# A change to a kernel

A Trainium2 kernel in Tile. Each change is traced through the code before it is run; then its result is given, and at the end why.

## The inputs

From the reference program:

~~~python
D_MODEL = 2048
BATCH = 1
SEQ = 256
DEPTH = 1
HEAD_DIM = 128
SB_HEADS = 6
SB_BLOCK = 128
DIL_GROUPS = ((128, 1), (512, 4), (2048, 16))
DIL_HEADS_PER_GROUP = 2
DIL_HEADS = DIL_HEADS_PER_GROUP * len(DIL_GROUPS)
GLA_HEADS = 4
GLA_DK = 128
GLA_DV = 256
GLA_GATE_RANK = 16
GLA_GATE_TAU = 16.0
GLA_CHUNK = 64
N_BRANCH = 3
D_FF = -(-8 * D_MODEL // (3 * 256)) * 256
N_MOD = 6
EPS = 1e-6
SB_W = SB_HEADS * HEAD_DIM
DIL_W = DIL_HEADS * HEAD_DIM
DIL_OUT_W = DIL_HEADS_PER_GROUP * HEAD_DIM
GLA_QK_W = GLA_HEADS * GLA_DK
GLA_V_W = GLA_HEADS * GLA_DV
IN_SPLITS = (SB_W, SB_W, SB_W, DIL_W, DIL_W, DIL_W, GLA_QK_W, GLA_QK_W, GLA_V_W, GLA_V_W, GLA_GATE_RANK, N_BRANCH * D_MODEL)
IN_WIDTH = sum(IN_SPLITS)
kernel_name = "hybrid_sb_dilated_gla_adaln_block"
_drawn_inputs = setup_inputs
def setup_inputs(seed: int = 0) -> dict:
    key = jax.random.key(seed)
    ks = jax.random.split(key, 20)
    L, D = DEPTH, D_MODEL
    def normal(k, shape, scale):
        return jax.random.normal(k, shape, jnp.float32) * scale
    return {
        "x": normal(ks[0], (BATCH, SEQ, D), 1.0),
        "c": normal(ks[1], (BATCH, D), 1.0),
        "w_ada": normal(ks[2], (L, D, N_MOD * D), 0.5 * D ** -0.5),
        "b_ada": normal(ks[3], (L, N_MOD * D), 0.02),
        "norm1_gain": 1.0 + normal(ks[4], (L, D), 0.02),
        "norm2_gain": 1.0 + normal(ks[5], (L, D), 0.02),
        "w_in": normal(ks[6], (L, D, IN_WIDTH), D ** -0.5),
        "sb_q_gain": 1.0 + normal(ks[7], (L, HEAD_DIM), 0.02),
        "sb_k_gain": 1.0 + normal(ks[8], (L, HEAD_DIM), 0.02),
        "dil_q_gain": 1.0 + normal(ks[9], (L, HEAD_DIM), 0.02),
        "dil_k_gain": 1.0 + normal(ks[10], (L, HEAD_DIM), 0.02),
        "w_gla_a": normal(ks[11], (L, GLA_GATE_RANK, GLA_QK_W), GLA_GATE_RANK ** -0.5),
        "b_gla_a": normal(ks[12], (L, GLA_QK_W), 0.02),
        "gla_out_gain": 1.0 + normal(ks[13], (L, GLA_DV), 0.02),
        "w_br_sb": normal(ks[14], (L, SB_W, D), SB_W ** -0.5),
        "w_br_dil": normal(ks[15], (L, DIL_OUT_W, D), DIL_OUT_W ** -0.5),
        "w_br_gla": normal(ks[16], (L, GLA_V_W, D), GLA_V_W ** -0.5),
        "w_out": normal(ks[17], (L, D, D), D ** -0.5),
        "w_ffn_in": normal(ks[18], (L, D, 2 * D_FF), D ** -0.5),
        "w_ffn_out": normal(ks[19], (L, D_FF, D), D_FF ** -0.5),
    }
def setup_inputs(seed=0):
    import zlib
    import numpy as np
    out = dict(_drawn_inputs(seed))
    spreads = {}
    factors = {'norm1_gain': 8.0,
     'norm2_gain': 8.0,
     'sb_q_gain': 28.673,
     'sb_k_gain': 30.827,
     'dil_q_gain': 8.0,
     'dil_k_gain': 8.0,
     'w_gla_a': 2.965,
     'b_gla_a': 41.957,
     'gla_out_gain': 8.0}
    for name, (base, spread) in spreads.items():
        noise = np.random.default_rng([zlib.crc32(name.encode()), seed]).standard_normal(out[name].shape)
        drawn = base * np.exp(spread * noise) if base else spread * noise
        out[name] = __import__('jax').numpy.asarray(drawn.astype(out[name].dtype))
    for name, factor in factors.items():
        out[name] = (out[name] * factor).astype(out[name].dtype)
    return out
~~~

## The kernel

This version passes the check below. Parts that the changes do not touch are left out, as marked.

~~~python
from contextlib import ExitStack, contextmanager, nullcontext
import numpy as np
import concourse.bass as bass
import concourse.tile as tile
from concourse import mybir
from concourse.masks import make_identity
from concourse._compat import with_exitstack
F32 = mybir.dt.float32
F32R = mybir.dt.float32r
U8 = mybir.dt.uint8
AF = mybir.ActivationFunctionType
ALU = mybir.AluOpType
AX = mybir.AxisListType
P = 128
T = 256
NT = T // P
D = 2048
KC = D // P
DFF = 5632
NB = 512
EPS = 1e-6
COL_A = 7680
COL_G = 7696
N_SB = 6
N_DIL = 6
N_GLA = 4
SEG_SHIFT1, SEG_SCALE1, SEG_GATE1, SEG_SHIFT2, SEG_SCALE2, SEG_GATE2 = range(6)
RATE_IN, RATE_MID, RATE_FFN = 0.8, 0.6, 0.4
DEFER = 4
AHEAD = 4000
WARM = (22, 43, 10, 3)
FIN = 13
GROUPS = ((0, 3), (3, 7), (7, 11), (11, 16))
PIECES = ((0, 3), (3, 4), (7, 4), (11, 2), (13, 3))
GLA_LEVELS = (1, 2, 4, 8, 16, 32, 64)
NFF = 11
RANK = 16
ROW_N1, ROW_N2, ROW_SBQ, ROW_SBK, ROW_DILQ, ROW_DILK, ROW_GB, ROW_GG = 16, 32, 48, 49, 50, 51, 52, 56
def shape_constants():
# ... lines 40 to 46 left out
    for window, dil in ((128, 1), (512, 4), (2048, 16)):
        ok = (delta >= 0) & (delta % dil == 0) & (delta <= window)
        dist.append(np.where(ok, delta, 1e30).astype(np.float32))
    dist = np.stack(dist, axis=1)
    masks = []
    for lv in GLA_LEVELS:
        seg = (i[:, None] // (2 * lv)) == (i[None, :] // (2 * lv))
        masks.append(seg & ((i[:, None] // lv) % 2 == 0) & ((i[None, :] // lv) % 2 == 1))
    masks.append(i[:, None] == i[None, :])
    masks = np.stack(masks, axis=1).astype(np.float32)
    return {"k_low": low, "k_causal": causal, "k_dist": dist, "k_lvl": masks}
@with_exitstack
def trunk(ctx: ExitStack, tc: tile.TileContext, I, out):
    nc = tc.nc
    const = ctx.enter_context(tc.tile_pool(name="const", bufs=1))
    slot = ctx.enter_context(tc.tile_pool(name="slot", bufs=1))
    wp = ctx.enter_context(tc.tile_pool(name="wp", bufs=4))
    sp = ctx.enter_context(tc.tile_pool(name="sp", bufs=3))
    psa = ctx.enter_context(tc.tile_pool(name="psa", bufs=4, space=bass.MemoryType.PSUM))
    psm = ctx.enter_context(tc.tile_pool(name="psm", bufs=4, space=bass.MemoryType.PSUM))
    far = ctx.enter_context(tc.tile_pool(name="far", bufs=1, space=bass.MemoryType.DRAM))
    uid = [0]
    def nm(base):
        uid[0] += 1
        return f"{base}_{uid[0]}"
    def S(tag, shape, dtype=F32):
        return slot.tile(shape, dtype, tag=tag, name=nm(tag))
    def small(shape, dtype=F32, bufs=8):
        return sp.tile(shape, dtype, tag="tiny", name=nm("tiny"), bufs=bufs)
    def scr(shape, dtype=F32):
        return sp.tile(shape, dtype, tag="scr", name=nm("scr"))
    def acc_bank(shape=None):
        return psa.tile(shape or [P, NB], F32, tag="acc", name=nm("acc"))
    def misc_bank(shape):
        return psm.tile(shape, F32, tag="misc", name=nm("misc"))
    @contextmanager
    def prio(offset=AHEAD):
        with tc.high_priority(offset=offset):
            start = tc.cur_priority
            yield
            n = tc.cur_priority - start
        tc.cur_priority += n
    state = {"rate": 0.0}
    bg = []
    after = []
    later = []
    def tick(n):
        state["due"] = state.get("due", 0.0) + n
        while state["due"] >= 1.0:
            state["due"] -= 1.0
            for work in (bg, after):
                if work and next(work[0], "end") == "end":
                    work.pop(0)
    def flush():
        while bg or after:
            tick(1)
    def load_weights(src, k0, k1, b, w=NB, spare=(), ahead=True):
        parts = []
        step = (2 * NB) // w
        with prio() if ahead else nullcontext():
            for ka in range(k0, k1, step):
                n = min(step, k1 - ka)
                raw = raw_tile(src, ka, b, n)
                i = len(spare) - (k1 - ka)
                if i >= 0:
                    hi = S(spare[i], [P, step, w], F32R)
                    lo = S(spare[i + 1], [P, step, w], F32R)
                else:
                    hi, lo = halves_room()
                with tc.issue_after(state["casts_after"]) if "casts_after" in state else nullcontext():
                    halve(hi[:, :n, :], lo[:, :n, :], raw[:, :n, :])
                parts += [(hi[:, i, :], lo[:, i, :]) for i in range(n)]
        return parts
    rooms = {"extra": (), "n": 0}
    def raw_tile(src, ka, b, n=2):
        i = rooms["n"] % (4 + len(rooms["extra"]))
        rooms["n"] += 1
        if i < 4:
            raw = wp.tile([P, 2, NB], F32, tag="raw", name=nm("raw"))
        else:
            raw = S(rooms["extra"][i - 4], [P, 2, NB])
        nc.sync.dma_start(raw[:, :n, :], src[b][:, ka : ka + n, :])
        return raw
    def halves_room():
        return [wp.tile([P, 2, NB], F32R, tag=tag, name=nm(tag), bufs=4) for tag in ("whi", "wlo")]
    def halve(hi, lo, raw):
        nc.scalar.copy(hi, raw)
        state["split"] = nc.vector.tensor_tensor(lo, raw, hi.bitcast(F32), op=ALU.subtract)
    def mm3(ps, lh, ll, rh, rl, start, stop, seeded=False):
        nc.tensor.matmul(ps, lh, rh, start=start, stop=False, skip_group_check=seeded)
        nc.tensor.matmul(ps, lh, rl, start=False, stop=False, skip_group_check=seeded)
        state["mm"] = nc.tensor.matmul(ps, ll, rh, start=False, stop=stop, skip_group_check=seeded)
    def block(pss, act, src, k0, k1, b, base=0, w=None, tiles=range(NT), go_on=False, more=False, seeded=False):
        if w is None:
            w = load_weights(src, k0, k1, b)
        for k in range(k0, k1):
            if (k - k0) % 2 == 0 and tiles[-1] == NT - 1:
                tick(state["rate"])
            if k - k0 == DEFER and later:
                with tc.issue_after(state["mm"].ins), prio():
                    later.pop()()
            wh, wl = w[k - k0]
            for t in tiles:
                h, l = act(base + k, t)
                mm3(pss[t], h, l, wh, wl, k == k0 and not go_on, k == k1 - 1 and not more, seeded)
    def split_from_psum(hi, lo, ps):
        nc.scalar.copy(hi, ps)
        nc.vector.tensor_tensor(lo, ps, hi.bitcast(F32), op=ALU.subtract)
    ident = const.tile([P, P], F32, name="ident")
    make_identity(nc, ident)
    made = next(i for i in reversed(nc.cur_bb.bb.instructions) if i.engine == mybir.EngineType.Pool)
    eps_c = const.tile([P, 3], F32, name="eps_c")
    nc.vector.memset(eps_c[:, 2:3], 1.0)
    ones_r = const.tile([P, P], F32R, name="ones_r")
    nc.vector.tensor_copy(ones_r, eps_c[:, 2:3].to_broadcast([P, P]))
    ones = ones_r.bitcast(F32)
    nc.vector.memset(eps_c[:, 0:1], EPS)
    nc.vector.memset(eps_c[:, 1:2], 1.5)
    nc.scalar.preload_act_table_set("natural_log_exp_and_others")
    first = prio(40000)
    first.__enter__()
    def by_chunk(name):
        return I[name].rearrange("o (k p) -> (o k) p", p=P)
    crow = S("H7", [P, P])
    nc.sync.dma_start(crow[0:KC, :], by_chunk("c"))
    c_ps = misc_bank([P, KC])
    c_turn = nc.tensor.transpose(c_ps, crow[:KC, :], ident[:KC, :KC])
    csil = const.tile([P, KC], F32, name="csil")
    ctmp = small([P, KC])
    nc.scalar.activation(ctmp, c_ps, AF.Exp, scale=-1.0)
    nc.vector.tensor_scalar(ctmp, ctmp, 1.0, None, op0=ALU.add)
    nc.vector.reciprocal(ctmp, ctmp)
    nc.vector.tensor_mul(csil, ctmp, c_ps)
    first.__exit__(None, None, None)
    rows = S("H6", [P, P])
    brow = S("H5", [P, P])
    vec = const.tile([P, 58], F32, name="vec")
    bada = const.tile([P, 96], F32, name="bada")
    def load_vectors():
        nc.sync.dma_start(rows[16:32, :], by_chunk("norm1_gain"))
        nc.sync.dma_start(brow[0:96, :], by_chunk("b_ada"))
        nc.sync.dma_start(rows[32:48, :], by_chunk("norm2_gain"))
        with tc.issue_after(made):
            for r, name in (
                (ROW_SBQ, "sb_q_gain"),
# ... lines 192 to 199 left out
    def turn_vectors():
        cols_ps = misc_bank([P, 64])
        nc.tensor.transpose(cols_ps[:, :58], rows[:58, :], ident[:58, :58])
        nc.scalar.copy(vec, cols_ps[:, :58])
        bada_ps = misc_bank([P, 96])
        state["row_turn"] = nc.tensor.transpose(bada_ps, brow[:96, :], ident[:96, :96])
        nc.scalar.copy(bada, bada_ps)
    def rsqrt_parts(ss, inv_n, shape):
        v = small(shape)
        nc.vector.tensor_scalar(v, ss, inv_n, EPS, op0=ALU.mult, op1=ALU.add)
        y = small(shape)
        nc.scalar.activation(y, v, AF.Ln)
        nc.scalar.activation(y, y, AF.Exp, scale=-0.5)
        z = small(shape)
        nc.vector.scalar_tensor_tensor(z, y, y, v, op0=ALU.mult, op1=ALU.mult)
        nc.vector.tensor_scalar(z, z, -0.5, 1.5, op0=ALU.mult, op1=ALU.add)
        return y, z
    def rsqrt(ss, inv_n, shape):
        v = small(shape)
        nc.vector.tensor_scalar(v, ss, inv_n, EPS, op0=ALU.mult, op1=ALU.add)
        y = small(shape)
        nc.scalar.activation(y, v, AF.Ln)
        nc.scalar.activation(y, y, AF.Exp, scale=-0.5)
        z = small(shape)
        nc.vector.tensor_mul(z, y, y)
        nc.vector.tensor_mul(z, z, v)
        nc.vector.tensor_scalar(z, z, -0.5, 1.5, op0=ALU.mult, op1=ALU.add)
        nc.vector.tensor_mul(y, y, z)
        return y
    w_ada = I["ada_rest"]
    def ada_mac(acc, raw, k):
        c = csil[:, k : k + 1]
        if k == 0:
            nc.vector.tensor_scalar(acc, raw, c, None, op0=ALU.mult)
        else:
            nc.vector.scalar_tensor_tensor(acc, raw, c, acc, op0=ALU.mult, op1=ALU.add)
    ADA_TAGS = ("T4", "T5", "OS0", "OS1", "OS2", "OD")
    mod1 = const.tile([P, 2, KC], F32, name="mod1")
    def ada_group(k0, k1, tags=ADA_TAGS, between=None):
# ... lines 239 to 242 left out
        for i in range(pieces):
# ... lines 244 to 247 left out
            for k in range(KC):
                with prio():
                    raw = S(tags[count % len(tags)], [P, 2, w])
                    nc.sync.dma_start(raw, I[f"ada_{a}_{m}"][k])
                    with tc.issue_after(state["macs_after"]) if "macs_after" in state else nullcontext():
                        ada_mac(acc, raw, k)
                count += 1
                if k < KC - 1:
                    yield
            if between is not None:
                between()
            with prio():
                c = slice(a - k0, a - k0 + m)
                sums = small([P, 2, m])
# ... lines 262 to 267 left out
    def column_sum(ps, acc):
        return nc.tensor.matmul(ps, acc, ones[:, 0:1], start=True, stop=True)
    def turned_sums(dst, acc, behind=None):
        n = dst.shape[1]
        ps = misc_bank([P, n, P])
        for i in range(n):
            with tc.issue_after(behind) if behind is not None else nullcontext():
                nc.tensor.transpose(ps[:, i, :], acc[:, i * P : (i + 1) * P], ident)
        nc.vector.reduce_sum(dst, ps, axis=AX.X)
    def finish_columns(ps, dst, seg, k0, gain_row=None):
        n = dst.shape[1]
        o = seg * KC + k0
        nc.vector.tensor_tensor(dst, ps, bada[:, o : o + n], op=ALU.add)
        if gain_row is not None:
            g = vec[:, gain_row + k0 : gain_row + k0 + n]
            state["finish"] = nc.vector.scalar_tensor_tensor(dst, dst, 1.0, g, op0=ALU.add, op1=ALU.mult)
    ring = {"tags": ("AR0", "AR1"), "n": 0}
    def araw(shape, dtype=F32):
        ring["n"] += 1
        return S(ring["tags"][ring["n"] % len(ring["tags"])], shape, dtype)
    macs = []
    def mac():
        acc, j, k, raw, done = macs.pop(0)
        with tc.issue_after(state["split"].ins):
            ada_mac(acc[j], raw, k)
        if done is not None:
            after.append(done)
    def ada_segment_steps(acc, seg, done):
        for k in range(KC):
            for j in range(2):
                while len(macs) >= len(ring["tags"]):
                    mac()
                raw = araw([P, 2 * NB])
                c0 = (seg - 2) * D + j * 2 * NB
                with prio():
                    nc.sync.dma_start(raw, w_ada[k * P : (k + 1) * P, c0 : c0 + 2 * NB])
                macs.append((acc, j, k, raw, done if (k, j) == (KC - 1, 1) else None))
                yield
    def last_macs():
        while macs:
            mac()
            yield
    xT = [S(f"T{j}", [P, 4, T]) for j in range(4)]
    xin = [S(f"A{9 + j}", [P, 2, NB]) for j in range(4)]
    def load_x():
        for t in range(NT):
            for hf in range(2):
                nc.sync.dma_start(
                    xin[2 * t + hf].rearrange("p a b -> p (a b)"),
                    I["x"][t * P : (t + 1) * P, hf * 2 * NB : (hf + 1) * 2 * NB],
                )
    def norm1():
# ... lines 320 to 335 left out
        act(z, z, AF.Identity, bias=eps_c[:, 1:2], scale=-0.5)
        diag = S("H3", [P, NT, P])
        for t in range(NT):
            act(col(r, t), col(y, t), AF.Copy, scale=col(z, t))
            act(diag[:, t, :], ident, AF.Copy, scale=col(r, t))
        for j in range(4):
            for t in range(NT):
                ps = misc_bank([P, 4, P])
                for i in range(4):
                    xs = xin[2 * t + j // 2][:, j % 2, i * P : (i + 1) * P]
                    state["turn"] = nc.tensor.matmul(ps[:, i, :], xs, diag[:, t, :], start=True, stop=True)
                state["turned"] = nc.scalar.copy(xT[j][:, :, t * P : (t + 1) * P], ps)
    def keep_warm(n):
        ps = acc_bank()
        for _ in range(n):
            state["warm"] = nc.tensor.matmul(ps, ones_r, wide, start=True, stop=True)
    wide = S("H2", [P, NB], F32R)
    nc.vector.tensor_copy(wide, ones[:, 0:1].to_broadcast([P, NB]))
    hT = ([S(f"H{j}", [P, 4, T], F32R) for j in range(4)], [S(f"H{4 + j}", [P, 4, T], F32R) for j in range(4)])
    def make_h(k, sh, sc, early=False):
        src = xT[k // 4][:, k % 4, :]
        hf = scr([P, T])
        hi = hT[0][k // 4][:, k % 4, :]
        done = nc.scalar.activation(hi, src, AF.Identity, bias=sh, scale=sc)
        state.setdefault("h_first", done)
        state["h_hi"] = done
        if early:
            nc.vector.tensor_scalar(hf, src, sc, sh, op0=ALU.mult, op1=ALU.add)
        else:
            nc.scalar.activation(hf, src, AF.Identity, bias=sh, scale=sc)
        state["h_lo"] = nc.vector.tensor_tensor(hT[1][k // 4][:, k % 4, :], hf, hi.bitcast(F32), op=ALU.subtract)
    def h_at(k, t):
        c = slice(t * P, (t + 1) * P)
        return hT[0][k // 4][:, k % 4, c], hT[1][k // 4][:, k % 4, c]
    w_in = I["w_in"]
    A = [None] * 13
# ... lines 372 to 374 left out
    LAST = len(GROUPS) - 1
    def proj_block(g, b, w=None, carry=False):
        k0, k1 = GROUPS[g]
        go_on = bool(carried)
        pss = carried.pop() if go_on else [acc_bank() for _ in range(NT)]
        seeded = g == LAST and not go_on
        if seeded:
            with prio():
                for t in range(NT):
                    nc.scalar.copy(pss[t], A[b][:, t, :])
            go_on = True
        block(pss, h_at, w_in, k0, k1, b, w=w, go_on=go_on, more=carry, seeded=seeded)
        if carry:
            carried.append(pss)
            return
        with prio():
            first = A[b] is None
            if first:
                A[b] = S(f"A{b}", [P, NT, NB])
            for t in range(NT):
                if first or seeded:
                    nc.scalar.copy(A[b][:, t, :], pss[t])
                else:
                    nc.vector.tensor_add(A[b][:, t, :], A[b][:, t, :], pss[t])
    gains = [None] * len(GROUPS)
    def h_group(g):
        k0, k1 = GROUPS[g]
        sh, sc = gains[g]
        for k in range(k0, k1):
            make_h(k, sh[:, k - k0 : k - k0 + 1], sc[:, k - k0 : k - k0 + 1], g == 0)
    early = []
    def first_group():
        k0, n = GROUPS[0]
        w = n * P
        tags = tuple(f"A{j}" for j in range(9)) + ADA_TAGS
        raws = []
        def load(ks):
            for k in ks:
                raw = S(tags[k % len(tags)], [P, 2, w])
                nc.sync.dma_start(raw, I[f"ada_{k0}_{n}"][k])
                raws.append(raw)
        load(range(0, 3))
        early.extend(load_weights(w_in, 0, 2, orders[0][0], ahead=False))
        split = state["split"]
        load_x()
        load(range(3, KC))
        with tc.issue_after(c_turn.ins):
            keep_warm(WARM[0])
        with tc.issue_after(state["warm"].ins):
            turn_vectors()
        with tc.issue_after(state["row_turn"].ins):
            keep_warm(WARM[1])
        norm1()
        with tc.issue_after(state["turn"].ins):
            keep_warm(WARM[2])
        acc = S("ada", [P, 2, w])
        for k in range(KC - 1):
            with tc.issue_after(split.ins) if k > 3 else nullcontext():
                ada_mac(acc, raws[k], k)
        sh, sc = mod1[:, 0, 0:n], mod1[:, 1, 0:n]
        chunk = lambda q: slice(q * P, (q + 1) * P)
        def last_mac(q):
            return ada_mac(acc[:, :, chunk(q)], raws[KC - 1][:, :, chunk(q)], KC - 1)
        last_mac(0)
        last_mac(1)
        behind = state["warm"]
        for q in range(n):
            if q == 0:
                sums = misc_bank([P, 2])
                for j in range(2):
                    with tc.issue_after(behind.ins):
                        behind = column_sum(sums[:, j : j + 1], acc[:, j, chunk(q)])
            else:
                ps = misc_bank([P, 2, P])
                for j in range(2):
                    with tc.issue_after(behind.ins):
                        behind = nc.tensor.transpose(ps[:, j, :], acc[:, j, chunk(q)], ident)
                sums = small([P, 2])
                with tc.issue_after(state["h_lo"].ins):
                    nc.vector.reduce_sum(sums, ps, axis=AX.X)
            finish_columns(sums[:, 0:1], sh[:, q : q + 1], SEG_SHIFT1, q)
            finish_columns(sums[:, 1:2], sc[:, q : q + 1], SEG_SCALE1, q, ROW_N1)
            if q == 0:
                with tc.issue_after(state["finish"].ins):
                    last_mac(2)
            make_h(q, sh[:, q : q + 1], sc[:, q : q + 1], True)
            if q == 0:
                with tc.issue_after(state["h_first"].ins):
                    early.extend(load_weights(w_in, 2, n, orders[0][0], ahead=False))
        with tc.issue_after(behind.ins):
            keep_warm(WARM[3])
        gains[0] = (sh, sc)
    with prio(30000):
        load_vectors()
        first_group()
        state["casts_after"] = state["h_hi"].ins
        state["macs_after"] = state["h_lo"].ins
    qg_sb = const.tile([P, 2], F32, name="qgains")
    rs = P**-0.5
    nc.vector.tensor_scalar(qg_sb[:, 0:1], vec[:, ROW_SBQ : ROW_SBQ + 1], rs, None, op0=ALU.mult)
    nc.vector.tensor_scalar(qg_sb[:, 1:2], vec[:, ROW_DILQ : ROW_DILQ + 1], rs, None, op0=ALU.mult)
    for g in range(len(GROUPS) - 1):
        nxt = ada_group(*GROUPS[g + 1])
        steps = KC * -(-(GROUPS[g + 1][1] - GROUPS[g + 1][0]) // 4)
        done = 0
        for n, b in enumerate(orders[g]):
            while done < (steps * n // (FIN - 1) if g == 0 else steps * (n + 1) // FIN) and next(nxt, "end") != "end":
                done += 1
# ... lines 483 to 504 left out
    def head(c, t):
        return A[c // 4][:, t, (c % 4) * P : (c % 4 + 1) * P]
    def head2(c):
        return A[c // 4][:, :, (c % 4) * P : (c % 4 + 1) * P]
    def heads(b):
        return A[b].rearrange("p t (h d) -> p t h d", d=P)
# ... lines 511 to 513 left out
        places, o = [], 0
# ... lines 515 to 530 left out
    def qk_turn(parts, behind=None):
        for b, h0, h1, gain in parts:
            for h in range(h0, h1, 2):
                ps = misc_bank([P, NT, 2, P])
                for t in range(NT):
                    for i in range(2):
                        with tc.issue_after(behind) if behind is not None else nullcontext():
                            nc.tensor.transpose(ps[:, t, i, :], heads(b)[:, t, h + i, :], ident)
                nc.scalar.activation(heads(b)[:, :, h : h + 2, :], ps, AF.Copy, scale=gain(h))
# ... lines 540 to 546 left out
        hi = [o[:, 0] for o in os_]
        lo = [o[:, 1] for o in os_]
        qk_turn(sb_parts, state["mm"].ins)
        both = causal.unsqueeze(1).to_broadcast([P, 2, P])
        def on_diagonal(x):
            d = x.rearrange("p (b c) -> p b c", c=P)[:, 0:3:2, :]
            nc.vector.tensor_mul(d, d, both)
# ... lines 554 to 583 left out
    def gla():
        hl = S("T6", [P, KC, 2, RANK], F32R)
        raw = scr([P, KC, RANK])
# ... lines 587 to 638 left out
        def at(x, h, t):
            return x[:, h * T + t * P : h * T + (t + 1) * P]
        def scatter_diagonal():
            for t in range(NT):
                ps = misc_bank([P, N_GLA, P])
                for h in range(N_GLA):
                    nc.tensor.matmul(ps[:, h, :], at(kT, h, t), at(qT, h, t), start=True, stop=True)
                nc.vector.copy_predicated(
                    sc_same[:, t * N_GLA : (t + 1) * N_GLA, :],
                    lvl[:, len(GLA_LEVELS), :].unsqueeze(1).to_broadcast([P, N_GLA, P]), ps
                )
# ... lines 650 to 688 left out
        def vh(h, t):
            return A[11 + h // 2][:, t, (h % 2) * T : (h % 2 + 1) * T]
        og = []
        for t in range(NT):
            o = S(f"A{9 + t}", [P, N_GLA, T])
            for h2 in range(2):
# ... lines 695 to 704 left out
                for i in range(2):
                    nc.scalar.activation(o[:, 2 * h2 + i, :], ps[:, i, :], AF.Copy, scale=r[:, i : i + 1])
            og.append(o)
        return og
    dil_q = lambda h: qg_sb[:, 1:2]
    dil_k = lambda h: vec[:, ROW_DILK : ROW_DILK + 1]
    dil_parts = ((4, 2, 4, dil_q), (5, 0, 4, dil_q), (6, 0, 4, dil_k), (7, 0, 2, dil_k))
    def dilated():
        qk_turn(dil_parts, state["mm"].ins)
        prob = [S(f"T{j}", [P, 2, W3]) for j in range(3)]
        mx = const.tile([P, NT, N_DIL], F32, name="dmax")
        sm = const.tile([P, NT, N_DIL], F32, name="dsum")
        spans = ((0, P), (P, W3))
        for h in range(N_DIL):
# ... lines 719 to 725 left out
            nmx = small([P, NT])
            for t, (a, b) in enumerate(spans):
                nc.vector.reduce_max(mx[:, t, h : h + 1], lg[:, a:b], axis=AX.X)
                nc.vector.tensor_scalar(nmx[:, t : t + 1], mx[:, t, h : h + 1], -1.0, None, op0=ALU.mult)
# ... lines 730 to 735 left out
        G = lambda x, g: x[:, :, 2 * g : 2 * g + 2]
# ... lines 737 to 739 left out
        for g in range(3):
            nc.vector.tensor_tensor(G(lse, g), G(lse, g), m2, op=ALU.subtract)
        nc.scalar.activation(lse, lse, AF.Exp)
        den = small([P, NT, 2])
# ... lines 744 to 746 left out
    def mixture_rows(prob, sm, lse, den, spans):
        G = lambda x, g: x[:, :, 2 * g : 2 * g + 2]
        coef = const.tile([P, NT, N_DIL], F32, name="dcoef")
        for g in range(3):
            nc.vector.tensor_mul(G(coef, g), G(sm, g), den)
        nc.vector.reciprocal(coef, coef)
        nc.vector.tensor_mul(coef, coef, lse)
        for h in range(N_DIL):
            p = prob[h // 2][:, h % 2, :]
            for t, (a, b) in enumerate(spans):
                nc.vector.tensor_scalar(p[:, a:b], p[:, a:b], coef[:, t, h : h + 1], None, op0=ALU.mult)
    def mixture(prob):
        oT = S("OD", [P, 2, 2, T], F32R)
        for j in range(2):
            o = misc_bank([P, T])
            for g in range(3):
# ... lines 763 to 766 left out
                for i in range(3):
                    with tc.issue_after(state["mm"].ins):
                        nc.tensor.transpose(pt[:, i * P : (i + 1) * P], p[:, i * P : (i + 1) * P], ident)
                pT = scr([P, W3])
                nc.scalar.copy(pT, pt)
                nc.tensor.matmul(o, head(cv, 0), pT[:, 0:T], start=g == 0, stop=False)
                nc.tensor.matmul(o[:, P:T], head(cv, 1), pT[:, T:W3], start=False, stop=g == 2)
# ... lines 774 to 776 left out
    def columns(seg, acc):
        for _ in range(4):
            yield
        v = const.tile([P, KC], F32, name=nm("mod2"))
        for i in range(0, KC, 4):
            turned_sums(v[:, i : i + 4], acc[:, i * P : (i + 4) * P], state["mm"].ins)
            yield
        finish_columns(v, v, seg, 0, ROW_N2 if seg == SEG_SCALE2 else None)
        mod2[seg] = v
    def rows_of(name, seg, acc):
        quarters = [a[:, c : c + NB] for a in acc for c in (0, NB)]
        for j, q in enumerate(quarters):
            br = scr([1, NB])
            nc.sync.dma_start(br, I["b_ada"][:, seg * D + j * NB : seg * D + (j + 1) * NB])
# ... lines 791 to 794 left out
        for q in quarters:
            ps = misc_bank([P, NB])
            for c in (slice(0, T), slice(T, NB)):
                hl = S("T6", [P, 2, T], F32R)
                hi, lo = hl[:, 0, :], hl[:, 1, :]
                nc.scalar.copy(hi, q[:, c])
                nc.vector.tensor_tensor(lo, q[:, c], hi.bitcast(F32), op=ALU.subtract)
                yield
                yield
                with tc.issue_after(state["mm"].ins):
                    nc.tensor.matmul(ps[:, c], ones_r, hi, start=True, stop=False)
                    nc.tensor.matmul(ps[:, c], ones_r, lo, start=False, stop=True)
            nc.scalar.copy(q, ps)
            yield
        state[name] = quarters
    def halves(acc):
        return [acc[:, : 2 * NB], acc[:, 2 * NB :]]
    def background():
        for seg in (SEG_SHIFT2, SEG_GATE1, SEG_SCALE2):
            if seg == SEG_GATE1:
                acc = [S(f"T{4 + j}", [P, 2 * NB]) for j in range(2)]
                yield from ada_segment_steps(acc, seg, rows_of("gate1", seg, acc))
            else:
                acc = S("ada", [P, D])
                yield from ada_segment_steps(halves(acc), seg, columns(seg, acc))
        yield from last_macs()
    bg.append(background())
    for b in range(0, 3):
        proj_block(LAST, b)
# ... lines 824 to 836 left out
    for j in range(2):
        pss = [acc_bank() for _ in range(NT)]
        block(pss, h_at, w_in, 0, KC, 13 + j)
        r = S(f"A{j}", [P, NT, NB])
        with prio():
            for t in range(NT):
                nc.scalar.copy(r[:, t, :], pss[t])
        rr.append(r)
        if j == 0:
            groups = dilated()
    gtags = (("A2", "A3", "A4"), ("A7", "A8", "T0"))
    gates = {}
    def gate_block(n, br):
        pss = [acc_bank() for _ in range(NT)]
        block(pss, h_at, w_in, 0, KC, 15 + 4 * br + n)
        g = S(gtags[n % 2][br], [P, NT, NB])
        with prio():
            for t in range(NT):
                if n == 0:
                    nc.scalar.copy(g[:, t, :], pss[t])
                else:
                    nc.scalar.activation(g[:, t, :], pss[t], AF.Sigmoid)
        gates[n, br] = g
# ... lines 860 to 876 left out
    for j in range(2):
        hi = S(gtag[0][j], [P, 4, T], F32R)
        lo = S(gtag[1][j], [P, 4, T], F32R)
        for t in range(NT):
# ... lines 881 to 885 left out
            for par in range(2):
                gcol = vec[:, ROW_GG + par : ROW_GG + par + 1]
                src = ps[:, par:4:2, :]
                dh = hi[:, par:4:2, t * P : (t + 1) * P]
                dl = lo[:, par:4:2, t * P : (t + 1) * P]
                nc.scalar.activation(dh, src, AF.Copy, scale=gcol)
                nc.vector.scalar_tensor_tensor(dl, src, gcol, dh.bitcast(F32), op0=ALU.mult, op1=ALU.subtract)
        ogT[0].append(hi)
        ogT[1].append(lo)
    def sb_at(k, t):
        c = slice(t * P, (t + 1) * P)
        return sb_hi[k // 2][:, k % 2, c], sb_lo[k // 2][:, k % 2, c]
    def dil_at(k, t):
        c = slice(t * P, (t + 1) * P)
        return od[:, 0, k, c], od[:, 1, k, c]
    def gla_at(k, t):
        c = slice(t * P, (t + 1) * P)
        return ogT[0][k // 4][:, k % 4, c], ogT[1][k // 4][:, k % 4, c]
    ytags = (("A9", "A10"), ("A0", "A1"), ("T1", "T2"), ("A5", "A6"))
    yT = []
    def transpose_split(src, hi, lo, t):
        ps = misc_bank([P, 4, P])
        for i in range(4):
            nc.tensor.transpose(ps[:, i, :], src[:, i * P : (i + 1) * P], ident)
        c = slice(t * P, (t + 1) * P)
        split_from_psum(hi[:, :, c], lo[:, :, c], ps)
    def y_block(n):
        y = S("T3", [P, NT, NB])
        for br, (src, kc, act) in enumerate(
            ((I["w_br_sb"], 6, sb_at), (I["w_br_dil"], 2, dil_at), (I["w_br_gla"], 8, gla_at))
        ):
            pss = [misc_bank([P, NB]) if br == 1 else acc_bank() for _ in range(NT)]
            block(pss, act, src, 0, kc, n)
            with prio():
                for t in range(NT):
                    g = gates[n, br][:, t, :]
# ... lines 922 to 926 left out
        hi = S(ytags[n][0], [P, 4, T], F32R)
        lo = S(ytags[n][1], [P, 4, T], F32R)
        def turn():
            for t in range(NT):
                transpose_split(y[:, t, :], hi, lo, t)
        later.append(turn)
        yT.append((hi, lo))
    for br in range(3):
        gate_block(1, br)
# ... lines 936 to 944 left out
    def y_at(k, t):
        c = slice(t * P, (t + 1) * P)
        return yT[k // 4][0][:, k % 4, c], yT[k // 4][1][:, k % 4, c]
# ... lines 948 to 951 left out
    x2ss = const.tile([P, NT, 4], F32, name="x2ss")
    def residual(n, t, ps):
        xr = x2[n][:, t, :]
        tmp = scr([P, NB])
        nc.vector.tensor_mul(tmp, gate1[n], ps)
        nc.vector.tensor_add(xr, xr, tmp)
        junk = scr([P, NB])
        nc.scalar.activation(junk, xr, AF.Square, accum_out=x2ss[:, t, n : n + 1])
        nc.sync.dma_start(x2_far[:, n, t], xr)
    x2_far = far.tile([P, 4, NT, NB], F32, name="x2_far")
    def norm2(t):
# ... lines 963 to 966 left out
        for j in range(KC // 4):
# ... lines 968 to 983 left out
            hi = h2[0][j][:, :, c]
            nc.scalar.copy(hi, hf)
            nc.vector.tensor_tensor(h2[1][j][:, :, c], hf, hi.bitcast(F32), op=ALU.subtract)
    for n in range(4):
        xr = S(("A2", "A3", "A4", "A8")[n], [P, NT, NB])
        nc.sync.dma_start(xr, I["x"][:, n * NB : (n + 1) * NB].rearrange("(t p) c -> p t c", p=P))
        x2.append(xr)
    for n in range(3):
        pss = [acc_bank() for _ in range(NT)]
        block(pss, y_at, I["w_out"], 0, KC, n)
        with prio():
            for t in range(NT):
                residual(n, t, pss[t])
    w = load_weights(I["w_out"], 0, KC, 3, spare=("T0", "T3", "OS0", "OS1", "OS2", "OD", "A7", "A11"))
    flush()
    sh2, sc2 = mod2[SEG_SHIFT2], mod2[SEG_SCALE2]
    h2 = ([S(f"H{j}", [P, 4, T], F32R) for j in range(4)], [S(f"H{4 + j}", [P, 4, T], F32R) for j in range(4)])
    for t in range(NT):
        ps = acc_bank()
        block({t: ps}, y_at, None, 0, KC, 0, w=w, tiles=(t,))
        with prio():
            residual(3, t, ps)
            norm2(t)
    def h2_at(k, t):
        c = slice(t * P, (t + 1) * P)
        return h2[0][k // 4][:, k % 4, c], h2[1][k // 4][:, k % 4, c]
    ftags = ["A0", "A1", "A5", "A6", "A7", "A9", "A10", "A11", "A12", "T0", "T1", "T2", "T3", "T4", "T5",
             "OS0", "OS1", "OS2", "OD", "KD", "H0", "H1"]
    w_ff = I["w_ffn_in"]
    def gate2_bg():
        acc = halves(S("ada", [P, D]))
        yield from ada_segment_steps(acc, SEG_GATE2, rows_of("gate2", SEG_GATE2, acc))
        yield from last_macs()
    state["rate"] = RATE_FFN
    ring["tags"] = ("AR0", "AR1", "KC")
    act = []
    act_sums = []
    LATE = {8: ("KC", "AR0"), 9: ("AR1", "A15")}
    def left_sums(tags, scratch, xh, xl):
        hi, lo = (S(tag, [P, 4, 2, P], F32R) for tag in tags)
        full, raw = S(scratch[0], [P, 4, T]), S(scratch[1], [P, 4, 2, P])
        nc.vector.tensor_tensor(full, xh.bitcast(F32), xl.bitcast(F32), op=ALU.add)
        (a0, a1), (b0, b1) = ([full[:, c : c + 2, t * P : (t + 1) * P] for t in range(NT)] for c in (0, 2))
        nc.vector.tensor_tensor(raw[:, 0], a1, b1, op=ALU.add)
        nc.vector.tensor_tensor(raw[:, 1], raw[:, 0], a0, op=ALU.subtract)
        nc.vector.tensor_tensor(raw[:, 2], a0, a1, op=ALU.subtract)
        nc.vector.tensor_tensor(raw[:, 3], b0, raw[:, 1], op=ALU.subtract)
        nc.scalar.copy(hi, raw)
        nc.vector.tensor_tensor(lo, raw, hi.bitcast(F32), op=ALU.subtract)
        return hi, lo
    def paired(act, sums, places, src, b0, b1, p0, p1, k1):
        (c11, c21), (c12, c22) = p0, p1
        n = len(sums)
        side, held = misc_bank([P, NB]), scr([P, NB])
        def halved(raw):
            hi, lo = halves_room()
            halve(hi, lo, raw)
            return hi, lo
        def differ(x, y, tag=None, into=None):
            d = S(tag, [P, 2, NB]) if into is None else into
            nc.vector.tensor_tensor(d, x, y, op=ALU.subtract)
            return d
        with prio():
            raws = [(raw_tile(src, 4 * g, b0), raw_tile(src, 4 * g, b1)) for g in range(n)]
            raws = [r + (raw_tile(src, 4 * g + 2, b0), raw_tile(src, 4 * g + 2, b1)) for g, r in enumerate(raws)]
            first = [halved(r[0]) for r in raws]
            t1 = [differ(r[1], r[0], p[0]) for p, r in zip(places, raws)]
            first += [halved(t) for t in t1]
            t2 = [differ(r[3], t, p[1]) for p, r, t in zip(places, raws, t1)]
            first += [halved(t) for t in t2]
            first += [halved(r[2]) for r in raws]
            first += [halved(differ(r[3], r[1], p[0])) for p, r in zip(places, raws)]
        rest = []
        for q in range(2 * n):
            g, k = q % n, 4 * n + 2 * q
            w = load_weights(src, k, k + 2, b0)
            with prio():
                rest.append((w, halved(raws[g][3] if q < n else differ(raws[g][2], t2[g], into=t2[g]))))
        def add(dst):
            with prio(2 * AHEAD):
                nc.vector.tensor_tensor(dst, c21, held, op=ALU.add)
        def times(ps, left, right, g, start=False):
            hi, lo = right
            for i in range(2):
                h, l = left(g, i)
                mm3(ps, h, l, hi[:, i, :], lo[:, i, :], start and i == 0, i == 1, seeded=True)
        def product(ps, left, start=False):
            for g in range(n):
                times(ps, left, first.pop(0), g, start and g == 0)
        total = lambda q: lambda g, i: (sums[g][0][:, q, i, :], sums[g][1][:, q, i, :])
        part = lambda c, t: lambda g, i: act(4 * g + c + i, t)
        product(c11, part(0, 0), True)
        with prio(2 * AHEAD):
            nc.scalar.copy(c21, c11)
        product(side, total(0), True)
        with prio(2 * AHEAD):
            nc.scalar.copy(held, side)
        product(c21, total(1))
        add(c12)
        product(c11, part(2, 0))
        product(c21, total(2))
        add(c22)
        for q, (w, right) in enumerate(rest):
            k = 4 * n + 2 * q
            block(p0, act, None, k, k + 2, 0, w=w, go_on=True, more=True, seeded=True)
            if q < n:
                times(c12, total(3), right, q)
            else:
                times(c21, part(2, 1), right, q - n)
        block(p0, act, src, 8 * n, k1, b0, go_on=True, seeded=True)
    for i in range(NFF):
        pg = [acc_bank() for _ in range(NT)]
        if i == 0:
            w = load_weights(w_ff, 0, KC, 0, spare=("A12", "KD", "A9", "A10", "A0", "A1", "T1", "T2"))
            for t in range(NT):
                block(pg, h2_at, None, 0, KC, 0, w=w, tiles=(t,))
            bg.append(gate2_bg())
            pu = [acc_bank() for _ in range(NT)]
        else:
            pu = [acc_bank() for _ in range(NT)]
            state["rate"] = (2 if i < 7 else 4) * RATE_FFN
            paired(h2_at, h2_sums, [("A13", "A14")], w_ff, i, NFF + i, pg, pu, KC)
            state["rate"] = 0.0
            if i in LATE:
                assert not macs
                with prio():
                    act_sums.append(left_sums(LATE[i], ("A13", "A14"), *act[i - min(LATE)]))
        sgs = []
        with prio():
            for t in range(NT):
                sg = scr([P, NB])
                nc.scalar.activation(sg, pg[t], AF.Silu)
                sgs.append(sg)
        if i == 0:
            block(pu, h2_at, w_ff, 0, KC, NFF)
            h2_sums = [left_sums(("A2", "A3"), ("A13", "A14"), h2[0][0], h2[1][0])]
            rooms["extra"] = ("A4", "A8")
        else:
            block(pu, h2_at, w_ff, 4, KC, NFF + i, go_on=True, seeded=True)
        hi = S(ftags[2 * i], [P, 4, T], F32R)
        lo = S(ftags[2 * i + 1], [P, 4, T], F32R)
        with prio():
            for t in range(NT):
                nc.vector.tensor_mul(sgs[t], sgs[t], pu[t])
        def turn(sgs=sgs, hi=hi, lo=lo):
            for t in range(NT):
                transpose_split(sgs[t], hi, lo, t)
        later.append(turn)
        act.append((hi, lo))
    rooms["extra"] = ()
    x2 = []
    for n in range(4):
        xr = S(("A2", "A3", "A4", "A8")[n], [P, NT, NB])
        nc.sync.dma_start(xr, x2_far[:, n])
        x2.append(xr)
    def act_at(k, t):
        c = slice(t * P, (t + 1) * P)
        return act[k // 4][0][:, k % 4, c], act[k // 4][1][:, k % 4, c]
    LASTK, LASTC = 4, NB // 2
    def add_out(n, t, ps, a=0, end=NB, base=0, store=True):
        tmp = scr([P, end - a])
        nc.vector.tensor_mul(tmp, gate2[n][:, a:end], ps[:, a - base : end - base])
        xr = x2[n][:, t, a:end]
        nc.vector.tensor_add(xr, xr, tmp)
        if store:
            nc.sync.dma_start(out[t * P : (t + 1) * P, n * NB + a : n * NB + end], xr)
    KF = 4 * NFF
    CUT = KF - 14
    w_fo = I["w_ffn_out"]
    K0 = 4 * len(act_sums)
    for n in range(4):
        if n % 2 == 0:
            rooms["extra"] = ("H4", "H5", "H6", "H7")
            both = [[acc_bank() for _ in range(NT)] for _ in range(2)]
            paired(act_at, act_sums, [("A13", "A14"), ("H2", "H3")], w_fo, n, n + 1, *both, KF)
        pss = both[n % 2]
        if n == 3:
            rooms["extra"] = ()
            block(pss, act_at, w_fo, K0, CUT, n, more=True, go_on=True, seeded=True)
            w = load_weights(w_fo, CUT, KF, n, spare=[f"H{j}" for j in range(2, 8)])
            block(pss, act_at, None, CUT, KF, 0, w=w, tiles=(0,), go_on=True, seeded=True)
            with prio():
                add_out(n, 0, pss[0])
            block(pss, act_at, None, CUT, KF - LASTK, 0, w=w, tiles=(1,), go_on=True, more=True, seeded=True)
            side = acc_bank()
            for cols, ps in ((slice(0, NB - LASTC), pss[1][:, : NB - LASTC]), (slice(NB - LASTC, NB), side[:, :LASTC])):
                for k in range(KF - LASTK, KF):
                    wh, wl = w[k - CUT]
                    h, l = act_at(k, 1)
                    mm3(ps, h, l, wh[:, cols], wl[:, cols], k == KF - LASTK and cols.start > 0, k == KF - 1, seeded=True)
                if cols.start == 0:
                    add_out(n, 1, pss[1], end=NB - LASTC)
                    add_out(n, 1, pss[1], NB - LASTC, store=False)
            add_out(n, 1, side, NB - LASTC, base=NB - LASTC)
        else:
            if n == 1:
                block(pss, act_at, w_fo, K0, KF, n, go_on=True, seeded=True)
            if n == 0:
                flush()
                gate2 = state["gate2"]
            with prio():
                for t in range(NT):
                    add_out(n, t, pss[t])
_INS = ["x", "c", "b_ada", "norm1_gain", "norm2_gain", "sb_q_gain", "sb_k_gain", "dil_q_gain", "dil_k_gain", "w_gla_a",
        "b_gla_a", "gla_out_gain"]
def in_blocks(w, starts):
    k = w.shape[0] // P
    return np.stack([w[:, c : c + NB].reshape(k, P, NB).transpose(1, 0, 2) for c in starts])
def laid_out(w):
    blocks = lambda a: range(0, a.shape[1], NB)
    gates = [COL_G + NB * i for i in range(12)]
    out = {"w_in": in_blocks(w["w_in"], [NB * i for i in range(15)] + gates)}
    out["in_a"] = w["w_in"][:, COL_A : COL_A + RANK].reshape(KC, P, RANK).transpose(1, 0, 2)
    for name in ("w_br_sb", "w_br_dil", "w_br_gla", "w_out", "w_ffn_in", "w_ffn_out"):
        out[name] = in_blocks(w[name], blocks(w[name]))
    ada = w["w_ada"][:, : 2 * D].reshape(KC, P, 2, KC, P)
    for a, m in PIECES:
        out[f"ada_{a}_{m}"] = ada[:, :, :, a : a + m].reshape(KC, P, 2, m * P)
    out["ada_rest"] = w["w_ada"][:, 2 * D :]
    return {name: np.ascontiguousarray(a) for name, a in out.items()}
def kernel(**inputs):
    import concourse.bacc as _bacc
    from concourse.bass_utils import run_bass_kernel_spmd as _run
    nc = _bacc.Bacc("TRN2", target_bir_lowering=False, num_devices=1, dynamic_dma_scratch_size=4096)
    arrays, aps = {}, {}
    for name in _INS:
        a = np.ascontiguousarray(inputs[name])
        if a.ndim == 3:
            a = a.reshape(a.shape[1:])
        arrays[name] = a
    arrays.update(laid_out({n: np.asarray(a).reshape(a.shape[1:]) if np.ndim(a) == 3 else np.asarray(a) for n, a in inputs.items()}))
    arrays.update(shape_constants())
    for name, a in arrays.items():
        aps[name] = nc.dram_tensor(name, a.shape, mybir.dt.from_np(a.dtype), kind="ExternalInput").ap()
    out = nc.dram_tensor("out", (T, D), F32, kind="ExternalOutput").ap()
    with tile.TileContext(nc) as tc:
        trunk(tc, aps, out)
    r = _run(nc, [arrays], core_ids=[0])
    return r.results[0]["out"].reshape(1, T, D)
~~~

## The check

Each version is built for the chip and then run in the instruction-level simulator with its race detector on. The run must end, and the outputs must be finite and agree with the reference within bounds. A version can fail by a data race, a semaphore race, a deadlock, NaN or inf, wrong values, a read of memory that it has not written, or a refusal by the build. The simulator fills memory that was never written with NaN and refuses most reads of bytes that still belong to an earlier tile. Tile gives a tile its slot at its first write; tiles of one tag take their slots in the order in which the code first writes them, while other ready work may be reordered; a deadlock over slots is found when the kernel is built.

## Change 1, to the kernel above

~~~diff
--- before.py
+++ after.py
@@ -131,7 +131,10 @@
         return [wp.tile([P, 2, NB], F32R, tag=tag, name=nm(tag), bufs=4) for tag in ("whi", "wlo")]
     def halve(hi, lo, raw):
         nc.scalar.copy(hi, raw)
-        state["split"] = nc.vector.tensor_tensor(lo, raw, hi.bitcast(F32), op=ALU.subtract)
+        state["split"] = in_order(lo, raw, hi.bitcast(F32), op=ALU.subtract)
+    def in_order(*args, **kw):
+        with tc.issue_after(state["split"].ins) if "ordered" in state else nullcontext():
+            return nc.vector.tensor_tensor(*args, **kw)
     def mm3(ps, lh, ll, rh, rl, start, stop, seeded=False):
         nc.tensor.matmul(ps, lh, rh, start=start, stop=False, skip_group_check=seeded)
         nc.tensor.matmul(ps, lh, rl, start=False, stop=False, skip_group_check=seeded)
@@ -1041,18 +1044,23 @@
             return hi, lo
         def differ(x, y, tag=None, into=None):
             d = S(tag, [P, 2, NB]) if into is None else into
-            nc.vector.tensor_tensor(d, x, y, op=ALU.subtract)
+            state["split"] = in_order(d, x, y, op=ALU.subtract)
             return d
         with prio():
             raws = [(raw_tile(src, 4 * g, b0), raw_tile(src, 4 * g, b1)) for g in range(n)]
             raws = [r + (raw_tile(src, 4 * g + 2, b0), raw_tile(src, 4 * g + 2, b1)) for g, r in enumerate(raws)]
+            t1 = [differ(r[1], r[0], p[0]) for p, r in zip(places, raws)]
             first = [halved(r[0]) for r in raws]
-            t1 = [differ(r[1], r[0], p[0]) for p, r in zip(places, raws)]
-            first += [halved(t) for t in t1]
-            t2 = [differ(r[3], t, p[1]) for p, r, t in zip(places, raws, t1)]
+            t2 = []
+            for p, r, t in zip(places, raws, t1):
+                first.append(halved(t))
+                t2.append(differ(r[3], t, p[1]))
             first += [halved(t) for t in t2]
-            first += [halved(r[2]) for r in raws]
-            first += [halved(differ(r[3], r[1], p[0])) for p, r in zip(places, raws)]
+            t3 = []
+            for p, r in zip(places, raws):
+                first.append(halved(r[2]))
+                t3.append(differ(r[3], r[1], p[0]))
+            first += [halved(t) for t in t3]
         rest = []
         for q in range(2 * n):
             g, k = q % n, 4 * n + 2 * q
@@ -1118,6 +1126,7 @@
             block(pu, h2_at, w_ff, 0, KC, NFF)
             h2_sums = [left_sums(("A2", "A3"), ("A13", "A14"), h2[0][0], h2[1][0])]
             rooms["extra"] = ("A4", "A8")
+            state["ordered"] = True
         else:
             block(pu, h2_at, w_ff, 4, KC, NFF + i, go_on=True, seeded=True)
         hi = S(ftags[2 * i], [P, 4, T], F32R)
@@ -1130,10 +1139,9 @@
                 transpose_split(sgs[t], hi, lo, t)
         later.append(turn)
         act.append((hi, lo))
-    rooms["extra"] = ()
     x2 = []
     for n in range(4):
-        xr = S(("A2", "A3", "A4", "A8")[n], [P, NT, NB])
+        xr = S(f"H{4 + n}", [P, NT, NB])
         nc.sync.dma_start(xr, x2_far[:, n])
         x2.append(xr)
     def act_at(k, t):
@@ -1153,14 +1161,14 @@
     K0 = 4 * len(act_sums)
     for n in range(4):
         if n % 2 == 0:
-            rooms["extra"] = ("H4", "H5", "H6", "H7")
+            rooms["extra"] = ("A4", "A8", "H2", "H3")[: 2 + n]
             both = [[acc_bank() for _ in range(NT)] for _ in range(2)]
-            paired(act_at, act_sums, [("A13", "A14"), ("H2", "H3")], w_fo, n, n + 1, *both, KF)
+            paired(act_at, act_sums, [("A13", "A14"), ("A2", "A3")], w_fo, n, n + 1, *both, KF)
         pss = both[n % 2]
         if n == 3:
             rooms["extra"] = ()
             block(pss, act_at, w_fo, K0, CUT, n, more=True, go_on=True, seeded=True)
-            w = load_weights(w_fo, CUT, KF, n, spare=[f"H{j}" for j in range(2, 8)])
+            w = load_weights(w_fo, CUT, KF, n, spare=("H2", "H3", "H4", "H5", "A2", "A3"))
             block(pss, act_at, None, CUT, KF, 0, w=w, tiles=(0,), go_on=True, seeded=True)
             with prio():
                 add_out(n, 0, pss[0])
@@ -1181,9 +1189,16 @@
             if n == 0:
                 flush()
                 gate2 = state["gate2"]
+                with prio():
+                    for t in range(NT):
+                        add_out(n, t, pss[t])
+                continue
+            kept = S("H4", [P, NT, NB])
             with prio():
                 for t in range(NT):
-                    add_out(n, t, pss[t])
+                    nc.scalar.copy(kept[:, t, :], pss[t])
+            for t in range(NT):
+                add_out(n, t, kept[:, t, :])
 _INS = ["x", "c", "b_ada", "norm1_gain", "norm2_gain", "sb_q_gain", "sb_k_gain", "dil_q_gain", "dil_k_gain", "w_gla_a",
         "b_gla_a", "gla_out_gain"]
 def in_blocks(w, starts):
~~~

### Trace

1. Hunks in order.
- `halve`: the `lo` subtraction goes through new `in_order`, which, once `"ordered"` is in `state`, adds an edge on VectorE to the last `state["split"]`.
- `differ`: also through `in_order`, and now sets `state["split"]`. `paired` reorders: t1 first, then r0 halves, t1 halves alternating with t2, then t2 halves, r2 halves alternating with t3, then t3 halves.
- After i = 0 of the FFN loop: `state["ordered"] = True`.
- `rooms["extra"] = ()` is removed after the loop; x2 moves from A2, A3, A4, A8 to H4..H7.
- Output loop: extra raws are `("A4", "A8", "H2", "H3")[: 2 + n]`; the second place is A2/A3 instead of H2/H3; the last spares are H2, H3, H4, H5, A2, A3.
- n = 0 adds its output and continues; n = 1 and 2 copy PSUM to `kept` in H4 and add from there.

2. `in_order`. `state["split"]` exists by i = 0, since `load_weights` has run many times. It is a VectorE instruction and so is each traced one, so `issue_after` does add the edge. From then on every weight split and every `differ` runs in code order on VectorE. The operands are unchanged, so legality is unchanged.

3. Order of `first` for n = 2. Appends give r0_0, r0_1, t1_0, t1_1, t2_0, t2_1, r2_0, r2_1, t3_0, t3_1. The products pop r0, t1, t2, r2, t3, each for g = 0, 1. The order matches. t3 is written to A13 after `halved(t1)` and t2 have read t1, so Tile's release of t1 comes from earlier code. Values are sound here.

4. Halves rooms, four slots. Ten rooms are traced before any matmul, so the fifth waits for the matmuls of the first. The matmuls consume in the same order as the rooms are made, and `add` is not tied to a split. The rest list (w, right per q) is consumed in order too. No cycle arises from the rooms.

5. Raw ring. `i = rooms["n"] % (4 + len(rooms["extra"]))`: residues 0 to 3 take a slot of tag `raw` (four slots), 4 takes A4, 5 takes A8. FFN with one group: raws s1..s4 plus the two rest weights are six consecutive indices, so each residue appears once. No raw of one call meets a held one, and older raws are freed by splits earlier in code. This closes for i = 1..10.

6. Output loop, n = 0. `len(act_sums)` is 2 (i = 8 and 9), so eight raws are made, then four rest weights. Extra is now `("A4", "A8")`, so the ring has 6 places where the old one had 8. Which residue does it start on? Count `raw_tile` calls:
- blocks 0..12 of `w_in`, groups of 3, 4, 4, 5 chunks: 2+2+2+3 = 9 each, 117;
- blocks 13 and 14: 16; twelve gate blocks of 8: 96;
- four y blocks, 3+1+4 each: 32; `w_out`: 32;
- FFN i = 0: 8+8 = 16;
- FFN i = 1..10: 4+2+4 in `paired`, 6 in the `pu` block: 16 each, 160.
The sum is 469, and 469 % 6 = 1. Some proj and y lines are left out; the count takes each block's printed k-range once.

7. The eight raws from residue 1:
- s1 r0_0, s2 r1_0, s3 r0_1: tag `raw`;
- s4 r1_1: residue 4, A4; s5 r2_0: residue 5, A8;
- s6 r3_0: residue 0, s7 r2_1: 1, s8 r3_1: 2, all tag `raw`.
Four slots hold s1, s2, s3, s6. s7 needs one freed: r0_0 is done after t1_0 and its halves. s8 takes r0_1's slot likewise. Both releases need only s1..s4, and rooms 1 and 2. The eight raws get placed.

8. The rest weights. Index s9 is 477, residue 3, tag `raw`: r1_0's slot is free after t3_0. s10 is 478, residue 4, A4: r1_1 is free after t3_1. Both come earlier in code. s11 is 479, residue 5, A8, for q = 2. A8 holds r2_0 (473 % 6 = 5). Who reads r2_0 last? `halved(r[2])` in `first`, and then in the rest loop at q = 2, g = 0: `differ(raws[g][2], t2[g], into=t2[g])`.

9. That `differ` stands after `w = load_weights(src, k, k + 2, b0)` in the same trip. `load_weights` traces the DMA into s11 and then `halve`, which sets `state["split"]` to the subtraction that reads s11. `differ` then goes through `in_order` and gets an edge to that subtraction. Follow the waits:
- the DMA into s11 needs A8, hence the release of r2_0;
- the release needs the q = 2 `differ`;
- that `differ` is ordered behind the split of s11;
- the split reads s11, hence needs the DMA.
This is a closed cycle. Without the edge, `differ` could have gone first, as its inputs r2_0 and t2_0 are ready. With it no schedule exists.

10. Does the finding hang on the count? Try the other starting residues. At 0, s5 and s11 both fall on A4, the same cycle. At 2, r0_1 sits in A4, so s8 finds only r1_0, r3_0 and other held raws in tag `raw`; at 3 s8 needs A4 and at 4 A8, both held by r1_0. r1_0 is released by t3_0, which is ordered behind t2_1 = `differ(r[3], t, p[1])`, which reads s8: again a cycle. Only residue 5 escapes, since there r0_1 is in tag `raw` and s8 can take its slot, s5 is in tag `raw` too, and s11 can take the slot of a finished weight. The hidden lines would have to shift the count by 4 modulo 6.

11. n = 2 uses four extras, a ring of 8: the eight raws take every place once, and s11 would share a residue with s3, which is r0_1, already done. So that call closes by itself.

12. x2 in H4..H7: h2's low halves are last read by the i = 10 block, earlier in code, and x2's first write is the DMA from `x2_far`. `kept` in H4 at n = 1 follows x2[0], whose last use is `add_out` at n = 0; the copy fills both `t` rows before `add_out` reads them. At n = 2 the earlier `kept` is finished. H6 and H7 stay with x2[2] and x2[3].

13. Last spares: six names, 14 chunks. `i = 6 - (44 - ka)` gives 0, 2, 4 at ka = 38, 40, 42, and four pairs use the four rooms. H5 was x2[1], done at n = 1; H4 was `kept`; A2/A3 held t1/t2. This closes.

14. Weighing. Values, PSUM use and the moved tiles hold up. The one fault is the slot cycle on A8 in the first output `paired`: a six-place ring together with forced split order. It is met when Tile schedules, before any run, and does not depend on timing. The forecast is a deadlock over slots found at build.

Verdict before the run: it deadlocks (chance of passing: 6 in 100).

### Result

The version deadlocked.

~~~text
DeadlockException: Deadlock detected!
Tile A8_2513_11682 (needed by I-11683, InstDMACopy from kernel.py::128) is waiting for a slot of tag 'A8' of pool 'slot' (bufs=1); all of that tag's slots are held by A8_2473_11602.
Tile H2_2689_12707 (needed by I-12708, InstDMACopy from kernel.py::128) is waiting for a slot of tag 'H2' of pool 'slot' (bufs=1); all of that tag's slots are held by H2_2637_12465.
Tile H3_2692_12713 (needed by I-12714, InstDMACopy from kernel.py::128) is waiting for a slot of tag 'H3' of pool 'slot' (bufs=1); all of that tag's slots are held by H3_2638_12467.
Tile raw_2529_11852 (needed by I-11853, InstDMACopy from kernel.py::128) is waiting for a slot of tag 'raw' of pool 'wp' (bufs=4); all of that tag's slots are held by raw_2475_11606, raw_2518_11693, raw_2523_11840, raw_2526_11846.
Tile A4_2550_11894 (needed by I-11895, InstDMACopy from kernel.py::128) is waiting for a slot of tag 'A4' of pool 'slot' (bufs=1); all of that tag's slots are held by A4_2532_11858.
If the tiles on a line above must be live at the same time, raise bufs= for their tag or give some of them another tag.
  line 1234, in kernel: with tile.TileContext(nc) as tc:
~~~

## Trying a fix

Step 9 found it: A8_2513_11682 is the weight s11, and its holder A8_2473_11602 is r2_0. The q = 2 `differ` must release r2_0, but `in_order` puts it behind the split of s11. Tracing `differ` before `load_weights` reverses that edge and keeps both the ring and the order.

~~~diff
--- before.py
+++ after.py
@@ -1065,7 +1065,9 @@
         for q in range(2 * n):
             g, k = q % n, 4 * n + 2 * q
+            with prio():
+                right = raws[g][3] if q < n else differ(raws[g][2], t2[g], into=t2[g])
             w = load_weights(src, k, k + 2, b0)
             with prio():
-                rest.append((w, halved(raws[g][3] if q < n else differ(raws[g][2], t2[g], into=t2[g]))))
+                rest.append((w, halved(right)))
         def add(dst):
             with prio(2 * AHEAD):
~~~

The q = 2 `differ` now waits only for earlier splits, so r2_0 frees A8 before s11 is loaded. s12 finds a free `raw` slot, and at n = 2 the ring of eight meets only finished raws. Rooms keep their order and no tile is added. The H2, H3, raw and A4 lines look like followers of the same stall. The risk is a second fault hidden behind it, in `kept` or the last spares; both recount cleanly. Chance of passing: 86 in 100.

The patched version passed the check.

The run confirms that tracing `differ` before `load_weights` cures the slot cycle; the patched version was not run on a chip. The ring of six and the rule of `in_order` stay. The forced order of the weight split and the same trip's `differ` is only turned round, in trips 2 and 3 of the output calls and in trip 1 of the FFN calls. Starts at residues 2 to 4 in step 10 would still close a cycle at the eighth raw, but this start is residue 1.

## Why change 1 failed

The rule comes from one slot of A8 and the forced VectorE order: the split that reads a load into a reused slot may not be ordered ahead of the last reader of the tile held there. Before change 1 there was neither the order edge nor, in this call, a ring of six. With eight places the q = 2 weight shared a residue with `raws[1][0]`, finished by then.

On a chip. The build stops while the instructions are being ordered, so no program exists and nothing reaches a chip.

The trace in hindsight. Steps 6 to 9 decided it. The result settles that the start was residue 1, so the left-out lines did not shift, modulo 6, the count on which step 6 rested. Step 10's sweep of the other start residues also recounts correctly.

Step 4 is false where it says "Ten rooms are traced before any matmul". For n = 2 `first` takes ten, and the rest loop takes eight more before `product(c11, ...)`, so 18; its conclusion does not change. Step 11's ring of eight for the output call at n = 2 stands on recount: by step 6's count the call starts at 513, residue 1 of 8, s11 lies eight places after s3 from any start, and the patched version built with that ring.

To carry over. When a change shrinks a rotating buffer ring, or forces an order on the engine that frees its tiles, work out the residue of each load. Where that place is a single slot, as A4 and A8 are here, check that the last reader of each tile is not ordered behind the user of the next load in that place; for a load that goes to tag `raw`, check that one of its four slots can come free.
